# A change to a kernel

A Trainium2 kernel in raw Bass. Each change is traced through the code before it is run; then its result is given, and at the end why.

## The inputs

From the reference program:

~~~python
D_MODEL = 1024
BATCH = 1
SEQ = 256
DEPTH = 2
SC_GROUPS = 8
SC_WIDTH = 512
SC_WIDTH_CONV = 3
CF_GROUPS = 8
CF_WIDTH = 512
CF_WIDTH_CONV = 31
EV_IN = 3 * SC_WIDTH + 2 * CF_WIDTH
EV_OUT_IN = SC_WIDTH + CF_WIDTH
LRU_HEADS = 8
LRU_WIDTH = 512
LRU_BLOCK = LRU_WIDTH // LRU_HEADS
LRU_CONV = 4
LRU_C = 8.0
DIL_PATTERNS = ((128, 1), (512, 4), (2048, 16))
N_DIL_GROUPS = len(DIL_PATTERNS)
DIL_HEADS = 4
DIL_HEAD_DIM = 64
DIL_OUT = DIL_HEADS * DIL_HEAD_DIM
DIL_QKV = N_DIL_GROUPS * DIL_OUT
ATTN_BLOCK = 128
OD_IN = 2 * LRU_WIDTH + 3 * DIL_QKV
OD_OUT_IN = LRU_WIDTH + DIL_OUT
D_FF = 2816
FFN_CONV = 3
N_EVEN = (DEPTH + 1) // 2
N_ODD = DEPTH // 2
EPS = 1e-6
N_HEADS = 8
HEAD_DIM = 128
N_KV_HEADS = 2
Q_PER_KV = N_HEADS // N_KV_HEADS
ATTN_WIDTH = N_HEADS * HEAD_DIM
KV_WIDTH = N_KV_HEADS * HEAD_DIM
IDX_HEADS = 8
IDX_DIM = 64
TOPK_MAX = 256
Q_BLOCK = 128
ROPE_THETA = 500000.0
ROPE_FRACTION = 4
SSD_EXPAND = 2
SSD_INNER = SSD_EXPAND * D_MODEL
SSD_GROUPS = 4
def setup_inputs(seed=0):
    out = dict(first_inputs(seed))
    for name, value in second_inputs(seed + 1).items():
        if name != "x":
            out[name + "_2"] = value
    return out
def setup_inputs(seed=0):
    import zlib
    import numpy as np
    out = dict(_drawn_inputs(seed))
    spreads = {}
    factors = {'ev_cf_conv_b': 2.984,
     'ev_cf_ln_b': 5.711,
     'od_lru_ba': 8.0,
     'od_lru_bx': 8.0,
     'od_q_norm_g': 7.817,
     'od_k_norm_g': 8.0,
     'ffn_conv_b': 5.003,
     'norm_mix_w_2': 2.769,
     'ssd_conv_b_2': 7.348,
     'ssd_norm_w_2': 5.156,
     'norm_ffn_w_2': 3.585,
     'ffn_conv_b_2': 7.187,
     'norm_final_w_2': 8.061,
     'ssd_d_2': 4.177}
    for name, (base, spread) in spreads.items():
        noise = np.random.default_rng([zlib.crc32(name.encode()), seed]).standard_normal(out[name].shape)
        drawn = base * np.exp(spread * noise) if base else spread * noise
        out[name] = __import__('jax').numpy.asarray(drawn.astype(out[name].dtype))
    for name, factor in factors.items():
        out[name] = (out[name] * factor).astype(out[name].dtype)
    return out
~~~

## The kernel

This version passes the check below. Parts that the changes do not touch are left out, as marked.

~~~python
from contextlib import ExitStack
import numpy as np
import concourse.bass as bass
from concourse import mybir
F32 = mybir.dt.float32
F32R = mybir.dt.float32r
BF16 = mybir.dt.bfloat16
ALU = mybir.AluOpType
ACT = mybir.ActivationFunctionType
AX_X = mybir.AxisListType.X
P = 128
T = 256
D = 1024
DC = D // P
RING = 4
WSLOTS = 3
ROUND_AHEAD, SPLIT_AHEAD = 3, 2
KC = 8
HALF = KC * P
WIDE = 2 * T
# ... lines 21 to 24 left out
NC4 = SC // P
# ... lines 26 to 29 left out
DIL_G, DIL_H, DIL_D = 3, 4, 64
DIL_W = DIL_G * DIL_H * DIL_D
FF = 2816
FC = FF // P
DOWN_GROUPS = ((0, 8), (8, 8), (16, 6))
HID = 14
UP_CHUNKS = range(HID), range(HID, FC)
# ... lines 37 to 43 stand in the diff
XCH = XI // P
SH, SG, SN = 32, 4, 128
XBC = XI + 2 * SG * SN
XBC_CH = XBC // P
SSD_TAPS = 4
ROPE_THETA, ROPE_FRACTION = 500000.0, 4
IN_SPLITS = (NH * HD, NKV * HD, NKV * HD, IH * ID, ID, IH, XI, XBC, SH, D, D)
FIRST = [("ev_cf", 4), ("ev_sc", 4), ("ev_b", 2), ("ev_out", 4),
# ... lines 52 to 58 stand in the diff
    where = {}
    for name, n in stages:
        where[name] = at
        at += n
    return where, at
AT, SECOND_AT = starts(FIRST, 0)
AT2, END2 = starts(SECOND, SECOND_AT)
PER_LAYER = END2 - SECOND_AT
# ... lines 67 to 72 stand in the diff
    return [depth(stage, n) for stage, count in FIRST for n in range(count)] + 2 * layer
DEPTH_OF = depths()
def columns(parts):
    where, at = {}, 0
    for name, n in parts:
        where[name] = at
# ... lines 79 to 84 left out
    ("fw0", FFN_TAPS * FC), ("fb0", FC), ("fw1", FFN_TAPS * FC), ("fb1", FC), ("final_g", DC)])
PCOL2, P_LAYER = columns([
    ("mix_g", DC), ("ffn_g", DC), ("ssd_w", SSD_TAPS * XBC_CH), ("ssd_b", XBC_CH), ("ssd_norm", XCH),
    ("ssd_d", XCH), ("dt_bias", 1), ("a_log", 1), ("fw", FFN_TAPS * 2 * FC), ("fb", 2 * FC)])
# ... lines 89 to 95 stand in the diff
class Semaphores:
    pass
class Slab:
    def __init__(self, sems, number):
        self.sems, self.number = sems, number
        self.bank, self.use = number % RING, number // RING
        self.slot, self.turn = number % WSLOTS, number // WSLOTS
        self.depth = DEPTH_OF[number]
        self.width = self.depth * P
    def ahead(self, by):
        return Slab(self.sems, self.number + by) if self.number + by < SLABS else None
# ... lines 107 to 111 left out
    def wait_used(self, eng, half):
        if self.number >= WSLOTS:
            eng.wait_ge(self.sems.lin_done, 2 * (self.number - WSLOTS) + half + 1)
    def wait_hi(self, eng, half):
        eng.wait_ge(self.sems.w_hi, 2 * self.number + half + 1)
    def wait_split(self, eng, half):
        eng.wait_ge(self.sems.w_lo[half], self.number + 1)
    def wait_bank_free(self, eng):
        if self.number >= RING:
            eng.wait_ge(self.sems.bank_free[self.bank], self.use)
    def wait_done(self, eng):
        eng.wait_ge(self.sems.lin_done, 2 * (self.number + 1))
    def wait_released(self, eng):
        eng.wait_ge(self.sems.bank_free[self.bank], self.use + 1)
# ... lines 126 to 136 left out
def build(nc, dram):
    ctx = ExitStack()
    with ctx:
        def sb(name, shape, dtype=F32):
            return ctx.enter_context(nc.sbuf_tensor(name, shape, dtype))
        def psum(name, shape):
            return ctx.enter_context(nc.psum_tensor(name, shape, F32))
        def sem(name):
            return ctx.enter_context(nc.semaphore(name))
# ... lines 146 to 151 left out
        s.lin_done = sem("lin_done")
# ... lines 153 to 179 left out
        s.y_sc_lo = sem("y_sc_lo")
        s.u_lo = sem("u_lo")
# ... lines 182 to 199 left out
        s.ln_mean = sem("ln_mean")
        s.ln_diff = sem("ln_diff")
        s.ln_sq = sem("ln_sq")
        s.ln_var = sem("ln_var")
# ... lines 204 to 206 left out
        s.u_ready = sem("u_ready")
# ... lines 208 to 239 left out
        s.rope_in = sem("rope_in")
        s.rope_done = sem("rope_done")
        s.dt_abs = sem("dt_abs")
        s.dt_e = sem("dt_e")
# ... lines 244 to 324 left out
        def hid_parts(layer, c, n=1):
# ... lines 326 to 341 left out
        small = sb("small", [P, 64])
        sqf = sq[:, :, :].rearrange("p c t -> p (c t)")
        lin = [psum(f"lin{i}", [P, 2, T]) for i in range(RING)]
        stat = psum("stat", [P, 2 * T])
        logit = psum("logit", [P, 4, T])
# ... lines 347 to 354 left out
        first_two = logit[:, :, :].rearrange("p (n h) t -> p n h t", h=2)
        zz = cut(36, 8).rearrange("p (b c) t -> p b c t", b=4)
        prod = cut(34, 2)
        zeros = sb("zeros", [P, T])[:, :]
# ... lines 359 to 374 left out
        q2, k2, v2, qi2, ki2 = cut(0, 8), cut(8, 2), cut(10, 2), cut(12, 4), cut(57, 2)
        xbc = cut(17, XBC_CH)
# ... lines 377 to 386 left out
        dscr = sq[:, 4:8, :]
# ... lines 388 to 397 left out
        def const(name, n=P):
            return cst[:, CCOL[name]:CCOL[name] + n]
        def pcol(name, n=0):
            return par[:, PCOL[name] + n, :]
        def pcol2(l, name, n=0):
            return par[:, P_FIRST + PCOL2[name] + l * P_LAYER + n, :]
        def slab_at(stage, n, l=None):
            return Slab(s, AT[stage] + n if l is None else AT2[stage] + l * PER_LAYER + n)
        def slabs(stage, body, l=None):
# ... lines 407 to 429 left out
        def take_over(eng, stage, half, l=None):
# ... lines 431 to 433 left out
        MERGED = (8, 9, 10, 11, 12, 13, 0, 1)
# ... lines 435 to 437 left out
        def stage_released(eng, stage, l=None):
# ... lines 439 to 442 left out
        block = ctx.enter_context(nc.Block())
# ... lines 444 to 478 left out
        def _(pool):
# ... lines 480 to 509 left out
            def opening(stage, layer, l=None):
                take_over(pool, stage, 1, l)
                for n in range(COUNT[stage]):
                    split_lo(pool, slab_at(stage, n, l).ahead(SPLIT_AHEAD), 0)
                    split_lo(pool, slab_at(stage, n, l).ahead(SPLIT_AHEAD), 1)
                    if n == 0:
                        scaled_lo(MIXER_OPENING[layer], scaled_set(layer))
            def weights(stage, l=None, both=False):
                def body(slab, n, j):
                    split_lo(pool, slab.ahead(SPLIT_AHEAD), 0)
                    if both:
                        split_lo(pool, slab.ahead(SPLIT_AHEAD), 1)
                if both:
                    take_over(pool, stage, 1, l)
                slabs(stage, body, l)
            def ffn(f, n, l=None):
# ... lines 526 to 534 left out
                def up(off, count):
                    def body(slab, n, j):
                        hi, lo = ffn_parts(layer, n)
# ... lines 538 to 540 left out
                        lo_part(pool, lo, prod[:, j % 2:j % 2 + 1, :], hi).then_inc(s.hid_split, 1)
# ... lines 542 to 564 left out
            ffn(0, 2)
            opening("od_lru", 1)
            weights("od_qk", both=True)
            weights("od_v", both=True)
# ... lines 569 to 576 stand in the diff
                    later = slab.ahead(SPLIT_AHEAD)
                    later.wait_split(pool, 1)
                    split_lo(pool, later, 0)
                slabs("xbc", paired_weights, l)
                for u in range(4):
# ... lines 582 to 585 left out
                    raw = acc[:, u % 2, :, :].rearrange("p c (a b) -> p (c a) b", b=P)
                    pool.wait_ge(s.da_out, 4 * l + u + 1)
                    a_hi, a_lo = raw_set(2 + l)
                    pool.tensor_copy(a_hi[out], raw).then_inc(s.a_hi, 1)
                    pool.wait_ge(s.a_hi, 4 * l + u + 1)
                    lo_part(pool, a_lo[out], raw, a_hi[out]).then_inc(s.a_lo, 1)
# ... lines 592 to 594 left out
                def bn_add(g):
                    pool.wait_ge(s.bn_sq, SG * l + g + 1)
                    part = group_squares(g)
                    pool.tensor_tensor(part[:, 0:2, :], part[:, 0:2, :], part[:, 2:4, :], ALU.add).then_inc(s.bn_pre, 1)
# ... lines 599 to 616 left out
        def _(pe):
# ... lines 618 to 621 left out
            def h_op(layer):
                return [tuple(part[:, c, :] for part in scaled_set(layer)) for c in range(DC)]
# ... lines 624 to 627 left out
            def paired_halves(slab, n, pairs, wait_chunk):
# ... lines 629 to 637 left out
                for k in range(last + 1):
                    if wait_chunk is not None:
# ... lines 640 to 646 left out
                mm.then_inc(s.lin_done, 1)
# ... lines 648 to 652 left out
                mm.then_inc(s.lin_done, 1)
            def hid_op(layer, chunks=range(KC)):
                return [tuple(part[:, 0, :] for part in hid_parts(layer, c)) for c in chunks]
            def tile_of(slab, half, k):
                part = slice(k * P, (k + 1) * P)
                return w_hi[slab.slot][:, half, part], w_lo[slab.slot][:, half, part]
            def slab_products(slab, rhs, waits=(None, None), between=None):
                slab.wait_bank_free(pe)
                wait_chunk, wait_rest = waits
                for half in range(2):
                    if half == 1 and between is not None:
                        between()
                    slab.wait_split(pe, half)
                    out = lin[slab.bank][:, half, :]
                    w = [tile_of(slab, half, k) for k in range(len(rhs))]
                    last = len(rhs) - 1
                    if half == 0 and wait_rest is not None:
                        for k, chunk in enumerate(rhs):
                            wait_chunk(k)
                            nc.tensor.matmul(out, w[k][0], chunk[0], start=(k == 0), stop=False)
                            nc.tensor.matmul(out, w[k][1], chunk[0], start=False, stop=False)
                        for k, chunk in enumerate(rhs):
                            wait_rest(k)
                            mm = nc.tensor.matmul(out, w[k][0], chunk[1], start=False, stop=(k == last))
                    else:
                        for k, chunk in enumerate(rhs):
                            if half == 0 and wait_chunk is not None:
# ... lines 680 to 685 stand in the diff
                slab.wait_split(pe, 1)
                for t in range(2):
                    if t == 1 and between is not None:
                        between()
                    out = lin[slab.bank][:, t, :].rearrange("p (a b) -> p a b", a=2)
# ... lines 691 to 695 left out
                mm.then_inc(s.lin_done, 2)
            def wide_products(stage, n, l, tokens, first=True, last=True, wait_chunk=None, between=None):
                slab = slab_at(stage, n, l)
                for half in range(2):
# ... lines 700 to 702 left out
                    for i in range(2):
                        chunk = tokens[2 * half + i]
                        if wait_chunk is not None:
# ... lines 706 to 712 left out
                    mm.then_inc(s.lin_done, 1)
# ... lines 714 to 719 left out
            def products(stage, rhs, l=None, waits=no_waits):
                slabs(stage, lambda slab, n, j: slab_products(slab, rhs, waits if n == 0 else no_waits), l)
# ... lines 722 to 735 left out
            def late_part(slab, rhs, chunks, last, wait_chunk, halves=(0, 1), first=0):
                for half in halves:
                    for k in chunks:
                        if half == 0:
                            wait_chunk(k)
                        mm = passes(lin[slab.bank][:, half, :], tile_of(slab, half, k), rhs[k],
                                    k == first and half == 0, k == last and half == 1)
                    if last in chunks:
                        mm.then_inc(s.lin_done, 1)
# ... lines 745 to 750 left out
                def wait_hi(k):
                    pe.wait_ge(s.h_hi, DC * n + k + 1)
                def wait_lo(k):
                    half = DC // 2
                    if k < half:
                        pe.wait_ge(s.h_lo_p, half * n + k + 1)
                    else:
                        pe.wait_ge(s.h_lo_v, half * n + k - half + 1)
                return wait_hi, wait_lo
            def gained_products(slab, operand, n):
                wait_hi, wait_lo = normed(n)
                def wait_chunk(c):
                    wait_hi(c)
                    wait_lo(c)
                late_products(slab, operand, DC - 2, wait_chunk)
                norm_mean(n)
            def scaled_number(number):
                def wait_hi(k):
                    pe.wait_ge(s.n_hi, DC * number + k + 1)
                def wait_lo(k):
                    half = DC // 2
                    if k < half:
                        pe.wait_ge(s.n_lo_p, half * number + k + 1)
                    else:
                        pe.wait_ge(s.n_lo_v, half * number + k - half + 1)
                return wait_hi, wait_lo
            def scaled(layer):
                return scaled_number(MIXER_OPENING[layer])
# ... lines 779 to 832 left out
            def first_products(rhs):
                wait_hi, wait_lo = normed(0)
                for half in range(2):
# ... lines 836 to 850 left out
                    mm.then_inc(s.lin_done, 1)
# ... lines 852 to 856 left out
            for n in (2, 3):
                slab_products(slab_at("ev_cf", n), h_op(0), scaled(0) if n == 2 else no_waits)
# ... lines 859 to 866 left out
            def ln_mean():
                pe.wait_ge(s.loaded_later, 64)
                for i, c in enumerate(CF_ORDER):
                    pe.wait_ge(s.cf_out, i + 1)
                    mm = nc.tensor.matmul(stat[:, 0:T], const("mean512"), cf_acc[:, c, :], start=(i == 0), stop=(i == NC4 - 1))
                mm.then_inc(s.ln_mean, 1)
            def ln_var():
                for k in range(NC4):
                    if k % 2 == 0:
                        pe.wait_ge(s.ln_sq, k // 2 + 1)
                    mm = nc.tensor.matmul(tr[:, 0:T], const("mean512"), sq[:, k, :],
# ... lines 878 to 910 stand in the diff
            ffn(0, 1)
            gained_products(slab_at("od_lru", 0), raw_op(1), 2)
            slab_products(slab_at("od_lru", 1), raw_op(1))
            for n in (2, 3):
                slab_products(slab_at("od_lru", n), h_op(1), scaled(1) if n == 2 else no_waits)
# ... lines 916 to 939 left out
            def at_logits(u):
                head, t = u // 2, u % 2
                lo = 64 * (head % 2)
# ... lines 943 to 949 left out
            def at_transposes(u):
# ... lines 951 to 956 left out
                for b in range(DIL_G * (t + 1)):
                    where = tr[:, b * P:b * P + P] if b < 4 else stat[:, T + (b - 4) * P:T + (b - 3) * P]
                    mm = nc.tensor.transpose(where, score[:, u % 2, b * P:b * P + P], ident)
                mm.then_inc(s.at_tr, 1)
            def at_values(u):
                head, t = u // 2, u % 2
                lo, nb = 64 * (head % 2), DIL_G * (t + 1)
# ... lines 964 to 990 left out
            for u in range(1, UNITS):
                if u + 2 == 4:
                    slab_at("od_qk", 5).wait_released(pe)
                if u in BESIDE:
                    half, k = BESIDE.index(u) // 2, BESIDE.index(u) % 2 * (NC4 // 2)
                    late_part(od_out[0], out_operand, range(k, k + NC4 // 2), OUT_LAST, wait_out_chunk, (half,))
# ... lines 997 to 1001 left out
            late_part(od_out[1], out_operand, range(NC4), OUT_LAST, wait_out_chunk)
            for slab in od_out[0:2]:
                late_part(slab, out_operand, range(NC4, OUT_LAST + 1), OUT_LAST, wait_out_chunk)
            closing(od_out[2:4], out_operand, None)
# ... lines 1006 to 1012 stand in the diff
                        pe.wait_ge(s.rope_done, 8 * l + 3)
                    else:
# ... lines 1015 to 1026 stand in the diff
                    mm = nc.tensor.transpose(tr[:, t * IH:(t + 1) * IH], dscr[WI_AT:WI_AT + IH, 2, t * P:t * P + P],
                                             ident[WI_AT:WI_AT + IH, WI_AT:WI_AT + IH])
                mm.then_inc(s.wi_tr, 1)
                for n in range(4):
                    slab_products(slab_at("q", n, l), operand)
# ... lines 1032 to 1048 left out
                def xbc_slab(slab, n, j):
# ... lines 1050 to 1052 left out
                    if n == 0:
                        pe.wait_ge(s.rope_done, 8 * l + 8)
# ... lines 1055 to 1066 left out
                def running_sums(c):
                    if c >= 2:
                        pe.wait_ge(s.ssd_exp, SH * l + 2 * c - 2)
                    for i in range(2):
                        head = ident_b[:, 2 * c + i:2 * c + i + 1].to_broadcast([P, P])
# ... lines 1072 to 1188 left out
        def _(act):
            def weights_hi(slab, halves=(0, 1)):
                if slab is None:
                    return
                part = slice(0, slab.width)
                for half in halves:
                    slab.wait_landed(act, half)
                    slab.wait_used(act, half)
                    nc.scalar.activation(w_hi[slab.slot][:, half, part], w_raw[slab.slot][:, half, part], ACT.Copy)\
                        .then_inc(s.w_hi, 1)
            def done(slab):
                slab.wait_done(act)
                weights_hi(slab.ahead(ROUND_AHEAD))
# ... lines 1202 to 1208 left out
            def scaled(number, hi):
                for c in range(DC):
                    written = c if c < DC // 2 else c | 1
                    act.wait_ge(s.n_f32, DC * number + written + 1)
                    nc.scalar.activation(hi[:, c, :], normed_f32(c), ACT.Copy).then_inc(s.n_hi, 1)
# ... lines 1214 to 1287 left out
            first, rest = slice(CCOL["mean1024"], CCOL["mean1024"] + P), slice(CCOL["mean1024"] + P, NCONST)
# ... lines 1289 to 1292 left out
            act.dma_start(cst[:, first], dram["consts"][:, first]).then_inc(s.loaded, 16)
# ... lines 1294 to 1296 left out
            def gained_hi(chunks):
                for c in chunks:
                    act.wait_ge(s.x_loaded[c // 2], 16)
                    nc.scalar.activation(raw_set(0)[0][:, c, :], x[:, c, :], ACT.Identity, scale=pcol("mix_g0", c)).then_inc(s.h_hi, 1)
# ... lines 1301 to 1315 left out
            norm_root(0)
            weights_hi(Slab(s, 2))
            act.dma_start(cst[:, rest], dram["consts"][:, rest]).then_inc(s.loaded_later, 16)
# ... lines 1319 to 1333 stand in the diff
                nc.scalar.activation(cf_sig[:, n, :], out_of(slab, n, 1), ACT.Sigmoid).then_inc(s.cf_sig, 1)
            opening("ev_cf", 0, cf_gate)
            for n in (2, 3):
                done(slab_at("ev_cf", n))
# ... lines 1338 to 1342 left out
            def shifted_copies():
                slab_at("ev_cf", CF_DVE).wait_released(act)
                for j in range(2):
                    of = slice(64 * j, 64 * j + 64)
                    act.dma_start(cf_two[0:64, j, :], u_pad[of, CF_DVE, :]).then_inc(s.cf_shifted, 16)
                    act.dma_start(cf_two[64:P, j, 0:T + 29], u_pad[of, CF_DVE, 1:T + 30]).then_inc(s.cf_shifted, 16)
# ... lines 1349 to 1351 left out
            def sc_copy(n):
# ... lines 1353 to 1355 left out
                nc.scalar.activation(sc_x[:, n, :], lin[slab.bank][:, 1, :], ACT.Copy).then_inc(s.bank_free[slab.bank], 1)
# ... lines 1357 to 1363 left out
            for c in CF_ORDER:
# ... lines 1365 to 1370 left out
                nc.scalar.activation(cf_acc[:, c, :], logit[:, c, :] if c < CF_DVE else tr[:, 0:T], ACT.Identity,
                                     bias=pcol("cf_b", c)).then_inc(s.cf_out, 1)
# ... lines 1373 to 1377 left out
            act.wait_ge(s.ln_var, 1)
# ... lines 1379 to 1444 left out
            def at_exp(u):
                n = DIL_G * (u % 2 + 1) * P
                act.wait_ge(s.at_max, u + 1)
                nc.scalar.activation(score[:, u % 2, 0:n], score[:, u % 2, 0:n], ACT.Exp,
                                     bias=small[:, 16 + u:17 + u], accum_out=small[:, 24 + u:25 + u]).then_inc(s.at_exp, 1)
            def at_copy(u):
                n = DIL_G * (u % 2 + 1) * P
                act.wait_ge(s.at_tr, u + 1)
                first = min(n, 4 * P)
# ... lines 1454 to 1457 left out
            def at_result(u):
                head, t = u // 2, u % 2
                lo = 64 * (head % 2)
# ... lines 1461 to 1484 left out
            ffn(1, 4, lambda c: pcol2(0, "mix_g", c))
            act.wait_ge(s.loaded_later, 64)
            for i in range(3):
# ... lines 1488 to 1507 stand in the diff
                    done(slab_at("q", n, l))
                    rectified(n)
                slab = slab_at("v", 0, l)
                done(slab)
                nc.scalar.activation(v2[:, :, :], lin[slab.bank][:, :, :], ACT.Copy).then_inc(s.bank_free[slab.bank], 1)
                def da_exp(u):
                    n = (u // 2 + 1) * P
                    act.wait_ge(s.da_max, 4 * l + u + 1)
                    for i in range(QPK):
                        ins = nc.scalar.activation(da_score[u % 2][:, i, 0:n], da_score[u % 2][:, i, 0:n], ACT.Exp,
                                                   bias=small[:, 16 + i:17 + i], accum_out=small[:, 24 + i:25 + i])
                    ins.then_inc(s.da_exp, 1)
                def xbc_silu(n):
                    slab_at("xbc", n, l).wait_released(act)
                    nc.scalar.activation(xbc[:, 2 * n:2 * n + 2, :], acc[:, n % 2, :, :], ACT.Silu).then_inc(s.xbc_silu, 1)
                def xbc_conv(slab, n, j):
                    slab.wait_done(act)
                    if n == 1:
                        act.wait_ge(s.dt_chain, DT_LINKS * (l + 1))
                        nc.scalar.activation(cum_parts[0:SH, :], dtb[0:SH, 2, :], ACT.Copy).then_inc(s.cum_hi, 1)
                    if n == 3:
                        act.wait_ge(s.dt_tr, l + 1)
                        nc.scalar.activation(neg_cum_sb[:, :], tr[:, 2 * SH:4 * SH], ACT.Copy, scale=-1.0)
                        nc.scalar.activation(dt_tok_sb[:, :], tr[:, 0:4 * SH], ACT.Copy).then_inc(s.dt_tok, 1)
                    if n >= 2:
                        act.wait_ge(s.xbc_silu, 12 * l + n - 1)
                    for i in range(2):
                        ins = nc.scalar.activation(acc[:, j % 2, i, :], lin[slab.bank][:, i, :], ACT.Identity,
                                                   bias=pcol2(l, "ssd_b", 2 * n + i),
                                                   scale=pcol2(l, "ssd_w", 3 * XBC_CH + 2 * n + i))
# ... lines 1538 to 1546 left out
                def ssd_decay(c):
                    act.wait_ge(s.ssd_seg, XCH * l + c + 1)
                    for head in (2 * c, 2 * c + 1):
                        nc.scalar.activation(decay[:, head % 4, 0:T], logit[:, head % 4, :], ACT.Exp, bias=neg_cum[:, 0, head:head + 1])
                        nc.scalar.activation(decay[:, head % 4, T:T + P], decay[:, head % 4, T:T + P], ACT.Exp,
                                             bias=neg_cum[:, 1, head:head + 1]).then_inc(s.ssd_exp, 1)
# ... lines 1553 to 1632 left out
        def _(dve):
# ... lines 1634 to 1647 left out
            def opening(stage, layer, gain, l=None):
                normalise(2 * layer, MIXER_OPENING[layer], *scaled_set(layer), gain)
                for i in range(2):
                    slab = slab_at(stage, 0, l).ahead(i) if i else slab_at(stage, 0, l)
                    slab.wait_done(dve)
                    tt(first_two[:, i, :, :], lin[slab.bank][:, :, :], std[:, 0, 0:T].unsqueeze(1).to_broadcast([P, 2, T]),
                       ALU.mult).then_inc(s.bank_free[slab.bank], 1)
            def weights(slab, halves=(1,)):
                for half in halves:
                    split_lo(dve, slab.ahead(SPLIT_AHEAD), half)
# ... lines 1658 to 1932 left out
            stt(lru_m[:, :, :], lru_m[:, :, :], 1.0, lru_th[:, :, :], ALU.add, ALU.mult).then_inc(s.lru_m2, 1)
# ... lines 1934 to 1950 left out
            tt(lru_hs[:, :, :], lru_hs[:, :, :], lru_gate[:, :, :], ALU.mult).then_inc(s.lru_y, 1)
# ... lines 1952 to 1964 left out
            dve.wait_ge(s.att_hi, 1)
            lo_part(nc.vector, raw_set(1)[1][:, NC4:NC4 + 2, :], acc[:, 0, :, :], raw_set(1)[0][:, NC4:NC4 + 2, :]).then_inc(s.att_lo, 1)
            take_over(dve, "od_out", 1)
# ... lines 1968 to 2001 stand in the diff
                        dve.wait_ge(s.dt_e, l + 1)
                        softplus_ratio(ch, mag, (adt, cum))
                    elif n < 3:
# ... lines 2005 to 2012 left out
                def index_scores(t, half):
# ... lines 2014 to 2018 left out
                    for i in range(4):
                        head, rel = 4 * half + i, ix_rel[:, b, 2 * (i % 2) + i // 2, 0:n]
# ... lines 2021 to 2027 left out
                def top_eights(t, rounds):
                    n = (t + 1) * P
                    for r in rounds:
                        now = ix_sc[:, 0, 0:n] if r == 0 else ix_w[:, (r - 1) % 2, 0:n]
                        ix.link(nc.vector.max(small[:, 0:8], now))
                        ix.link(nc.vector.match_replace(ix_w[:, r % 2, 0:n], small[:, 0:8], now, TAKEN))
                def selection(t):
                    n = (t + 1) * P
                    last = ix_w[:, (TOPK // 8 - 1) % 2, 0:n]
# ... lines 2037 to 2050 stand in the diff
                        top_eights(0, range(0, rounds // 2))
                    else:
                        weights(slab_at("v", 0, l))
                        top_eights(0, range(rounds // 2, rounds))
# ... lines 2055 to 2057 left out
                def da_mask(u):
# ... lines 2059 to 2068 left out
                    nc.vector.tensor_reduce(small[:, 16:20], sc4, AX_X, ALU.max, negate=True).then_inc(s.da_max, 1)
# ... lines 2070 to 2206 left out
                def merged_rest(b):
                    dve.wait_ge(s.merged_hi, 4 * l + b + 1)
                    hi, lo = hid_parts(2 + l, MERGED[2 * b], 2)
                    stt(lo, merged_in[b], 0.5, hi.bitcast(F32), ALU.mult, ALU.subtract).then_inc(s.merged_lo, 1)
                def merge(i):
# ... lines 2212 to 2219 left out
                    for t in range(2):
                        wide_bank("ps", 4 + 2 * i, t, l).wait_released(dve)
                        tt(merged[:, t, part], merged[:, t, part], parts[t], ALU.add).then_inc(s.merged_tok, 1)
# ... lines 2223 to 2246 left out
def constants():
    c = np.zeros((P, NCONST), np.float32)
    dil = np.zeros((P, NDIL), np.float32)
    def put(name, a):
        c[:a.shape[0], CCOL[name]:CCOL[name] + a.shape[1]] = a
    put("ident", np.eye(P))
# ... lines 2253 to 2272 stand in the diff
        seen = [(k <= q) & (q - k <= w) & ((q - k) % d == 0) for w, d in DIL]
        dil[:, DIL_AT[t]:DIL_AT[t] + DIL_G * n] = np.concatenate([np.where(m, 0.0, NEG)[rows, :n] for m in seen], axis=1)
        put(f"causal{t}", np.where(k <= q, 0.0, NEG)[rows, :n])
    put("halves", np.tile(np.eye(P // 2), (2, 1)))
    after = (k >= q).astype(np.float32)
    put("tril", np.concatenate([after[0:P, :], after[P:, P:]], axis=1))
    return c, dil
def slab_of(w, cols):
    kc = w.shape[0] // P
    w = w.reshape(kc, P, w.shape[1])
    halves = [[np.ascontiguousarray(w[:, :, c[h * P:(h + 1) * P]].transpose(1, 0, 2)).reshape(P, -1) for h in range(2)]
              for c in cols]
    return np.stack([np.stack(h, axis=1) for h in halves])
def tile(n, at=0):
    return np.arange(at + n * P, at + n * P + P)
def pair(a, b, at=0, at_b=None):
    return np.concatenate([tile(a, at), tile(b, at if at_b is None else at_b)])
def pairs(n, at=0):
    return [pair(2 * j, 2 * j + 1, at) for j in range(n // 2)]
def rotary_rows(dim):
    half = dim // ROPE_FRACTION // 2
    rest = np.arange(2 * half, dim)
    split = dim // 2 - half
    return np.concatenate([np.arange(half), rest[:split]]), np.concatenate([np.arange(half, 2 * half), rest[split:]])
def head_rows(first, n):
    lower, upper = rotary_rows(HD)
    return [np.concatenate([first + h * HD + part for h in (2 * j, 2 * j + 1) for part in (lower, upper)])
# ... lines 2300 to 2306 stand in the diff
    out = []
    rows = w.shape[0] // halves
    for p in range(halves):
        for first in range(0, w.shape[1], WIDE):
            for k in range(0, rows, 4 * P):
                at = p * rows + k
                block = w[at:at + 4 * P, first:first + WIDE].reshape(2, 2, P, WIDE)
# ... lines 2314 to 2318 left out
        part = slab_of(w[c0 * P:(c0 + n) * P], pairs(DC))
# ... lines 2320 to 2325 left out
    taps, half = w.shape[0] + 1, P // 2
# ... lines 2327 to 2331 left out
def kernel(**inputs):
# ... lines 2333 to 2346 left out
    for f in range(2):
        both = np.concatenate([i["ffn_w_gate"][f], i["ffn_w_up"][f]], axis=1)
# ... lines 2349 to 2351 left out
    at = np.cumsum((0,) + IN_SPLITS)
    stages = {name: [] for name, _ in SECOND}
    for l in range(2):
# ... lines 2355 to 2365 stand in the diff
        stages["v"].append(slab_of(w, pairs(2, at[2])))
        stages["xbc"].append(slab_of(w, pairs(XBC_CH, at[7])))
        stages["z"].append(slab_of(w, pairs(XCH, at[6])))
        stages["gates"].append(wide_slabs(w[:, at[9]:], 1))
# ... lines 2370 to 2372 left out
        for part, name in zip(UP_CHUNKS, ("upA", "upB")):
# ... lines 2374 to 2379 left out
    first = [i["mix_norm_g"][0], i["ffn_norm_g"][0], i["mix_norm_g"][1], i["ffn_norm_g"][1], i["ev_sc_conv_w"][0],
# ... lines 2381 to 2393 left out
    for n, w in enumerate((i["od_lru_wa"][0], i["od_lru_wx"][0])):
        for head in range(8):
            lo = 64 * (head % 2)
# ... lines 2397 to 2405 left out
~~~

## The check

Each version is built for the chip and then run in the instruction-level simulator with its race detector on. The run must end, and the outputs must be finite and agree with the reference within bounds. A version can fail by a data race, a semaphore race, a deadlock, NaN or inf, wrong values, a read of memory that it has not written, or a refusal by the build. The simulator fills memory that was never written with NaN and refuses most reads of bytes that still belong to an earlier tile.

## Change 1, to the kernel above

~~~diff
--- before.py
+++ after.py
@@ -37,7 +37,7 @@
 UP_A, UP_B = HID, FC - HID
 NH, HD, NKV = 8, 128, 2
 QPK = NH // NKV
-WI_AT = 64
+WI_AT = 32
 IH, ID = 8, 64
 TOPK = min(256, T // 4)
 XI = 2048
@@ -52,7 +52,7 @@
          ("upA0", UP_A), ("dnA0", 4), ("upB0", UP_B), ("dnB0", 8),
          ("od_lru", 4), ("od_qk", 6), ("od_v", 3), ("od_out", 4),
          ("upA1", UP_A), ("dnA1", 4), ("upB1", UP_B), ("dnB1", 8)]
-SECOND = [("kidtwi", 1), ("qi", 2), ("k", 1), ("q", 4), ("v", 1), ("xbc", 12), ("z", 8),
+SECOND = [("qi", 2), ("kidtwi", 1), ("k", 1), ("q", 4), ("v", 1), ("xbc", 12), ("z", 8),
           ("gates", 8), ("pa", 4), ("ps", 8), ("out", 4),
           ("upA", UP_A), ("dnA", 4), ("upB", UP_B), ("dnB", 8)]
 def starts(stages, at):
@@ -67,6 +67,8 @@
 SLABS = SECOND_AT + 2 * PER_LAYER
 COUNT = dict(FIRST + SECOND)
 def depth(stage, n):
+    if stage == "kidtwi":
+        return KC // 2
     return 6 if stage == "od_out" or (stage[:3] == "dnB" and n >= 4) else KC
 def depths():
     layer = [depth(stage, n) for stage, count in SECOND for n in range(count)]
@@ -89,7 +91,7 @@
 NPARAM = P_FIRST + 2 * P_LAYER
 CCOL, NCONST = columns([
     ("ident", P), ("mean1024", P), ("mean512", P), ("mean64", P),
-    ("cos_attn", T), ("sin_attn", T), ("cos_idx", T), ("cos_ki", T), ("sin_idx", T), ("sin_ki", T),
+    ("cos_attn", T), ("sin_attn", T), ("cos_idx", T), ("sin_idx", T),
     ("causal0", P), ("causal1", T), ("tril", T + P), ("halves", P // 2)])
 DIL_AT = (0, DIL_G * P)
 NDIL = DIL_G * (P + T)
@@ -569,8 +571,8 @@
             residual("od_out", 3)
             ffn(1, 4)
             for l in range(2):
-                opening("kidtwi", 2 + l, l)
-                weights("qi", l, both=True)
+                opening("qi", 2 + l, l)
+                weights("kidtwi", l, both=True)
                 for stage in ("k", "q", "v"):
                     weights(stage, l)
                 def paired_weights(slab, n, j):
@@ -680,6 +682,24 @@
                                 wait_chunk(k)
                             mm = passes(out, w[k], chunk, k == 0, k == last)
                     mm.then_inc(s.lin_done, 1)
+            def one_half_products(slab, rhs, waits):
+                wait_hi, wait_lo = waits
+                out = lin[slab.bank][:, 0, :]
+                slab.wait_bank_free(pe)
+                for k in range(KC):
+                    half, at = k // slab.depth, k % slab.depth
+                    if at == 0:
+                        slab.wait_split(pe, half)
+                    w = tile_of(slab, half, at)
+                    wait_hi(k)
+                    nc.tensor.matmul(out, w[0], rhs[k][0], start=(k == 0), stop=False)
+                    nc.tensor.matmul(out, w[1], rhs[k][0], start=False, stop=False)
+                for k in range(KC):
+                    half, at = k // slab.depth, k % slab.depth
+                    wait_lo(k)
+                    mm = nc.tensor.matmul(out, tile_of(slab, half, at)[0], rhs[k][1], start=False, stop=(k == KC - 1))
+                    if at == slab.depth - 1:
+                        mm.then_inc(s.lin_done, 1)
             def slab_tokens(slab, layer, between=None):
                 slab.wait_bank_free(pe)
                 slab.wait_split(pe, 0)
@@ -878,33 +898,22 @@
                                           start=(k == 0), stop=(k == NC4 - 1))
                 mm.then_inc(s.ln_var, 1)
             for n in range(COUNT["ev_sc"]):
-                slab_products(slab_at("ev_sc", n), h_op(0))
+                slab_products(slab_at("ev_sc", n), h_op(0), between=ln_mean if n == 3 else None)
                 if n == 2:
                     cf_products()
-            ln_mean()
             for n in range(COUNT["ev_b"]):
-                slab_products(slab_at("ev_b", n), h_op(0))
-                if n == 0:
-                    ln_var()
+                slab_products(slab_at("ev_b", n), h_op(0), between=ln_var if n == 0 else None)
             def wait_mixed(k):
-                pe.wait_ge(s.y_sc_lo, 1)
-            def gated_chunks(slab, operand, halves):
-                for half in halves:
-                    out = lin[slab.bank][:, half, :]
-                    for k in range(NC4, KC):
-                        w = tile_of(slab, half, k)
-                        pe.wait_ge(s.u_ready, k - NC4 + 1)
-                        nc.tensor.matmul(out, w[0], operand[k][0], start=(k == NC4 and half == 0), stop=False)
-                        nc.tensor.matmul(out, w[1], operand[k][0], start=False, stop=False)
-                    for k in range(NC4, KC):
-                        pe.wait_ge(s.u_lo, k - NC4 + 1)
-                        nc.tensor.matmul(out, tile_of(slab, half, k)[0], operand[k][1], start=False, stop=False)
+                if k < NC4:
+                    pe.wait_ge(s.y_sc_lo, 1)
+                else:
+                    pe.wait_ge(s.u_lo, k - NC4 + 1)
             ev_out = [slab_at("ev_out", j) for j in range(4)]
             for slab in ev_out[0:2]:
                 slab.wait_bank_free(pe)
                 for half in range(2):
                     slab.wait_split(pe, half)
-                gated_chunks(slab, hid_op(0), range(2))
+                late_part(slab, hid_op(0), range(NC4, KC), NC4 - 1, wait_mixed, first=NC4)
             for slab in ev_out[0:2]:
                 late_part(slab, hid_op(0), range(NC4), NC4 - 1, wait_mixed, first=NC4)
             closing(ev_out[2:4], hid_op(0), None)
@@ -1006,7 +1015,7 @@
             ffn(1, 3)
             def layer(l):
                 operand, raw = h_op(2 + l), raw_op(2 + l)
-                gained_products(slab_at("kidtwi", 0, l), raw, 4 + 2 * l)
+                gained_products(slab_at("qi", 0, l), raw, 4 + 2 * l)
                 def index_products(b):
                     t, half = b // 2, b % 2
                     if b == 0:
@@ -1015,12 +1024,13 @@
                         pe.wait_ge(s.ix_rel, 4 * l + b)
                     for i in range(4):
                         head = 4 * half + i
+                        lo = ID * (head % 2)
                         mm = nc.tensor.matmul(logit[:, 2 * (i % 2) + i // 2, 0:(t + 1) * P],
-                                              qi2[:, head // 2, t * P:t * P + P],
-                                              ki2[:, head % 2, 0:(t + 1) * P], start=True, stop=True)
+                                              qi2[lo:lo + ID, head // 2, t * P:t * P + P],
+                                              ki2[lo:lo + ID, 0, 0:(t + 1) * P], start=True, stop=True)
                     mm.then_inc(s.ix_mm, 1)
-                slab_products(slab_at("qi", 0, l), raw)
-                slab_products(slab_at("qi", 1, l), operand, scaled(2 + l))
+                slab_products(slab_at("qi", 1, l), raw)
+                one_half_products(slab_at("kidtwi", 0, l), operand, scaled(2 + l))
                 slab_products(slab_at("k", 0, l), operand)
                 pe.wait_ge(s.rope_in, l + 1)
                 for t in range(2):
@@ -1319,15 +1329,17 @@
             act.dma_start(cst[:, 0:P], dram["consts"][:, 0:P]).then_inc(s.loaded_later, 16)
             act.dma_start(gate_w[:, :, :], dram["gate_w"]).then_inc(s.loaded_later, 16)
             act.dma_start(dil, dram["dil"]).then_inc(s.loaded_later, 16)
-            def opening(stage, layer, evict, l=None):
+            def opening(stage, layer, evict=None, l=None):
                 first, second = slab_at(stage, 0, l), slab_at(stage, 0, l).ahead(1)
                 done(first)
                 scaled(MIXER_OPENING[layer], scaled_set(layer)[0])
-                first.wait_released(act)
-                evict(first, 0)
+                if evict is not None:
+                    first.wait_released(act)
+                    evict(first, 0)
                 done(second)
-                second.wait_released(act)
-                evict(second, 1)
+                if evict is not None:
+                    second.wait_released(act)
+                    evict(second, 1)
             def out_of(slab, n, half):
                 return first_two[:, n, half, :] if n < 2 else lin[slab.bank][:, half, :]
             def cf_gate(slab, n):
@@ -1488,20 +1500,20 @@
                 rows = slice(i * SH, (i + 1) * SH)
                 nc.scalar.activation(ident_b[rows, :], ident[rows, rows], ACT.Copy)
             def layer(l):
-                def step_input(slab, n):
-                    if n == 0:
-                        nc.scalar.activation(dscr[0:WI_AT + IH, 2, :], first_two[0:WI_AT + IH, 0, 1, :], ACT.Identity,
-                                             bias=pcol2(l, "dt_bias")[0:WI_AT + IH, :]).then_inc(s.rope_in, 1)
-                opening("kidtwi", 2 + l, step_input, l)
+                opening("qi", 2 + l, None, l)
                 nc.scalar.activation(small[0:SH, 40:41], pcol2(l, "a_log")[0:SH, :], ACT.Exp).then_inc(s.a_exp, 1)
-                act.wait_ge(s.dt_abs, l + 1)
-                nc.scalar.activation(dscr[0:SH, 3, :], dscr[0:SH, 3, :], ACT.Exp, scale=-1.0).then_inc(s.dt_e, 1)
+                slab = slab_at("kidtwi", 0, l)
+                slab.wait_done(act)
+                nc.scalar.activation(dscr[0:WI_AT + IH, 2, :], lin[slab.bank][0:WI_AT + IH, 0, :], ACT.Identity,
+                                     bias=pcol2(l, "dt_bias")[0:WI_AT + IH, :]).then_inc(s.rope_in, 1)
+                weights_hi(slab.ahead(ROUND_AHEAD))
                 def rectified(b):
                     n = (b // 2 + 1) * P
                     act.wait_ge(s.ix_mm, 4 * l + b + 1)
                     nc.scalar.activation(ix_rel[:, b, :, 0:n], logit[:, :, 0:n], ACT.Relu).then_inc(s.ix_rel, 1)
-                done(slab_at("qi", 1, l))
                 done(slab_at("k", 0, l))
+                act.wait_ge(s.dt_abs, l + 1)
+                nc.scalar.activation(dscr[0:SH, 3, :], dscr[0:SH, 3, :], ACT.Exp, scale=-1.0).then_inc(s.dt_e, 1)
                 act.wait_ge(s.wi_tr, l + 1)
                 nc.scalar.activation(small[:, 42:58], tr[:, 0:2 * IH], ACT.Copy).then_inc(s.wi_copied, 1)
                 for n in range(4):
@@ -1968,34 +1980,36 @@
             add_residual("od_out", None, 3)
             ffn(1, 4)
             def layer(l):
-                opening("kidtwi", 2 + l, lambda c: pcol2(l, "mix_g", c), l)
+                opening("qi", 2 + l, lambda c: pcol2(l, "mix_g", c), l)
                 rope_unit = [0]
-                def rope(out, slab, cos, sin):
-                    r, part = rope_unit[0], stat[:, :].rearrange("p (c t) -> p c t", t=T)
-                    raw = first_two[:, r, :, :] if r < 2 else lin[slab.bank]
-                    slab.wait_done(dve)
-                    lower, upper = slice(0, P // 2), slice(P // 2, P)
-                    tt(out, raw[:, :, :], cos, ALU.mult)
+                def rope(out, slab, cos, sin, block, rows=slice(0, P), copy=None):
+                    r, part = rope_unit[0], stat[:, :].rearrange("p (c t) -> p c t", t=T)[:, 0:out.shape[1], :]
+                    raw = first_two[:, r, :, :] if r < 2 else lin[slab.bank][:, 0:out.shape[1], :]
+                    if r < 2:
+                        slab.wait_released(dve)
+                    else:
+                        slab.wait_done(dve)
+                    tt(out[rows, :, :], raw[rows, :, :], cos[rows, :, :], ALU.mult)
                     if r:
                         dve.wait_ge(s.rope_done, 8 * l + r)
                     rope_unit[0] += 1
-                    for to, of in ((lower, upper), (upper, lower)):
-                        ins = tt(part[to, :, :], raw[of, :, :], sin[of, :, :], ALU.mult)
+                    for at in range(rows.start, rows.stop, 2 * block):
+                        lower, upper = slice(at, at + block), slice(at + block, at + 2 * block)
+                        for to, of in ((lower, upper), (upper, lower)):
+                            ins = tt(part[to, :, :], raw[of, :, :], sin[of, :, :], ALU.mult)
                     if r < 2:
                         ins.then_inc(s.rope_part, 1)
                         dve.wait_ge(s.rope_part, 2 * l + r + 1)
                     else:
                         ins.then_inc(s.bank_free[slab.bank], 1)
                         slab.wait_released(dve)
-                    tt(out, out, part, ALU.add).then_inc(s.rope_done, 1)
-                def tables(which):
-                    return [const(f"{f}_{which}", T).unsqueeze(1).to_broadcast([P, 2, T]) for f in ("cos", "sin")]
+                    if copy is not None:
+                        tt(out[copy, :, :], out[rows, :, :], part[rows, :, :], ALU.add)
+                    tt(out[rows, :, :], out[rows, :, :], part[rows, :, :], ALU.add).then_inc(s.rope_done, 1)
+                def tables(which, chunks=2):
+                    return [const(f"{f}_{which}", T).unsqueeze(1).to_broadcast([P, chunks, T]) for f in ("cos", "sin")]
                 dt, adt, cum = (dtb[0:SH, i, :] for i in range(3))
                 arg, mag = dscr[0:SH, 2, :], dscr[0:SH, 3, :]
-                dve.wait_ge(s.rope_in, l + 1)
-                stt(mag, arg, -1.0, arg, ALU.mult, ALU.max).then_inc(s.dt_abs, 1)
-                rope(ki2[:, :, :], slab_at("kidtwi", 0, l),
-                     *[const(f"{f}_idx", 2 * T).rearrange("p (c t) -> p c t", t=T) for f in ("cos", "sin")])
                 ch = Chain(dve, s.dt_chain, DT_LINKS * l)
                 def step_sizes(n):
                     if n == 0:
@@ -2037,14 +2051,17 @@
                     ix.link(ts(sel[:, t, 0:n], last, TAKEN / 2, NEG, ALU.is_gt, ALU.mult))
                     ix.link(tt(sel[:, t, 0:n], sel[:, t, 0:n], const(f"causal{t}", n), ALU.add))
                 for n in range(2):
-                    rope(qi2[:, 2 * n:2 * n + 2, :], slab_at("qi", n, l), *tables("idx"))
+                    rope(qi2[:, 2 * n:2 * n + 2, :], slab_at("qi", n, l), *tables("idx"), ID // 2)
+                dve.wait_ge(s.rope_in, l + 1)
+                stt(mag, arg, -1.0, arg, ALU.mult, ALU.max).then_inc(s.dt_abs, 1)
+                rope(ki2[:, 0:1, :], slab_at("kidtwi", 0, l), *tables("idx", 1), ID // 2, slice(ID, P), slice(0, ID))
                 take_over(dve, "k", 1, l)
                 weights(slab_at("k", 0, l))
-                rope(k2[:, :, :], slab_at("k", 0, l), *tables("attn"))
+                rope(k2[:, :, :], slab_at("k", 0, l), *tables("attn"), HD // 2)
                 rounds = TOPK // 8
                 for n in range(4):
                     weights(slab_at("q", n, l))
-                    rope(q2[:, 2 * n:2 * n + 2, :], slab_at("q", n, l), *tables("attn"))
+                    rope(q2[:, 2 * n:2 * n + 2, :], slab_at("q", n, l), *tables("attn"), HD // 2)
                     if n < 2:
                         index_scores(0, n)
                     elif n == 2:
@@ -2253,20 +2270,18 @@
     put("mean1024", np.full((P, P), 1 / 1024))
     put("mean512", np.full((P, P), 1 / 512))
     put("mean64", np.kron(np.eye(2), np.full((64, 64), 1 / 64)))
-    for name, dim, bases in (("attn", HD, (0,)), ("idx", ID, (0, 32))):
+    for name, dim, bases in (("attn", HD, (0,)), ("idx", ID, (0, ID))):
         rot = dim // ROPE_FRACTION
         half = rot // 2
         inv = np.float32(ROPE_THETA) ** (-np.arange(0, rot, 2, dtype=np.float32) / np.float32(rot))
         ang = np.arange(T, dtype=np.float32)[None, :] * inv.astype(np.float32)[:, None]
         cos, sin = np.ones((P, T), np.float32), np.zeros((P, T), np.float32)
         for at in bases:
-            cos[at:at + half] = cos[P // 2 + at:P // 2 + at + half] = np.cos(ang)
-            sin[at:at + half], sin[P // 2 + at:P // 2 + at + half] = np.sin(ang), -np.sin(ang)
+            to = at + dim // 2
+            cos[at:at + half] = cos[to:to + half] = np.cos(ang)
+            sin[at:at + half], sin[to:to + half] = np.sin(ang), -np.sin(ang)
         put(f"cos_{name}", cos)
         put(f"sin_{name}", sin)
-    second = (np.arange(P) % 64 >= 32)[:, None]
-    put("cos_ki", np.where(second, cos, 0))
-    put("sin_ki", np.where(second, sin, 0))
     q, k = np.arange(T)[:, None], np.arange(T)[None, :]
     for t in range(2):
         rows, n = slice(t * P, (t + 1) * P), (t + 1) * P
@@ -2300,7 +2315,7 @@
             for j in range(n // 2)]
 def index_rows(first, n):
     lower, upper = rotary_rows(ID)
-    chunks = [np.concatenate([first + h * ID + part for part in (lower, upper) for h in (2 * c, 2 * c + 1)])
+    chunks = [np.concatenate([first + h * ID + part for h in (2 * c, 2 * c + 1) for part in (lower, upper)])
               for c in range(n // 2)]
     return [np.concatenate(chunks[2 * j:2 * j + 2]) for j in range(n // 4)]
 def wide_slabs(w, halves):
@@ -2355,11 +2370,9 @@
         w = i["w_in_2"][l]
         lower, upper = (at[4] + part for part in rotary_rows(ID))
         dt, wi = np.arange(at[8], at[9]), np.arange(at[5], at[6])
-        unused = 256 - P - SH - IH
-        none = w.shape[1] + np.arange(unused)
-        stages["kidtwi"].append(slab_of(np.concatenate([w, np.zeros((D, unused), np.float32)], axis=1),
-                                        [np.concatenate([lower, none[0:32], upper, none[32:64],
-                                                         dt, lower, wi, none[64:], upper])]))
+        none = np.zeros((D, P - ID - SH - IH), np.float32)
+        small = np.concatenate([w[:, dt], w[:, wi], none, w[:, lower], w[:, upper]], axis=1)
+        stages["kidtwi"].append(small.reshape(1, 2, KC // 2, P, P).transpose(0, 3, 1, 2, 4).reshape(1, P, 2, HALF // 2))
         stages["qi"].append(slab_of(w, index_rows(at[3], IH)))
         stages["q"].append(slab_of(w, head_rows(at[0], NH)))
         stages["k"].append(slab_of(w, head_rows(at[1], NKV)))
~~~

### Trace

1. Inventory, in diff order.
- `WI_AT` goes 64 to 32.
- `SECOND` puts `qi` (2 slabs) before `kidtwi`, and `depth("kidtwi")` becomes 4, so its width is 512.
- `cos_ki` and `sin_ki` leave `cst`.
- Pool: `opening("qi")`, `weights("kidtwi", both=True)`.
- PE: new `one_half_products`; `ln_mean` and `ln_var` move between slab halves; `gated_chunks` is replaced by `late_part`; `qi` uses raw operands; index matmuls use 64 rows.
- ACT: `evict` is optional; `rope_in` now comes from `lin`; `dt_e` is later.
- DVE: `rope` gains block, rows and copy, with a new order.
- Host: tables, `index_rows` and the kidtwi packing.

2. Host packing of kidtwi. Columns are dt 0..31, wi 32..39, zeros 40..63 (128-64-32-8 = 24), lower 64..95, upper 96..127. `rotary_rows(64)` gives 8+24 = 32 rows in each part. The `[1024,128]` array reshapes to (1,2,4,128,128), and the transpose gives (1,P,half,at,col), finally `[1,P,2,512]`. Chunk k is half k//4, at k%4, which is exactly what `one_half_products` indexes. The loader and the final packing are left out; slabs of depth 6 already exist, so variable width is used, but its layout code cannot be checked.

3. Does `one_half_products` keep `lin_done` at two per slab? The second loop increments at k=3 and k=7. At k=3 all hi and lo reads of half 0 have been issued, and matmuls complete in program order, so `wait_used(half 0)` is met correctly. k=7 covers half 1. `start` appears only at k=0 and clears the bank; every later matmul covers the same columns, so it accumulates. `lin[...][:, 1, :]` stays unwritten. Its readers would be `rope`, which slices `0:out.shape[1]` = 0:1, and ACT, which reads index 0. Nobody printed reads half 1.

4. Raw against scaled. DVE `opening("qi")` multiplies slabs 0 and 1 by `std` into `first_two`; PE gives `qi` 0 and 1 `raw`. Slab 2 (kidtwi) uses `operand` with `scaled(2 + l)`, waiting `n_hi` then `n_lo` for every k. The following `k` slab needs no further wait. Scaling is consistent.

5. Weight splits, base number B. Pool at qi0 splits B+2, at qi1 B+3, at kidtwi B+4, both halves, the same three numbers as before. ACT rounds B+3 after qi0, B+4 after qi1, B+5 by `weights_hi(slab.ahead(ROUND_AHEAD))`, B+6 at `done(k)`. DVE then splits half 1 of B+5, whose rounding is earlier. No number is skipped.

6. Waiting cycle at layer start? PE kidtwi needs `n_hi` (ACT `scaled`, after qi0 done) and `n_lo`, neither of which needs kidtwi. ACT increments `rope_in` after kidtwi; DVE waits for it after two ropes that need only their own releases. `dt_abs` follows on DVE before `rope k`; ACT waits for it after `k` is done, and PE's k depends on neither. This finishes.

7. kidtwi's bank is read by ACT rows 0..39 and DVE rows 64..127. The rows lie in different quadrants, and `dve.wait_ge(s.rope_in, l + 1)` also precedes the DVE reads. `bank_free` is incremented once, by the last sine product, after ACT's read. For qi0 and qi1 the opening increments it once each and `r < 2` does not.

8. Rope arithmetic. For qi, `range(0,128,64)` gives pairs 0/32 and 64/96. Tables at bases 0 and 64 have `to = at + 32`, sin positive in the lower and negative in the upper; the lower output is lower·cos - upper·sin. For attn, base 0 and `to` 64 reproduce the old rows. For ki, `rows` is 64..128: one trip, blocks 64 and 96. Each two-input op has one PSUM input and one SBUF input, so the quadrant rule for two SBUF inputs is not touched.

9. The ki copy: `out[0:64] = out[64:128] + part[64:128]`, then the in-place add. The copy reads before the in-place write, in that order. The cosine product is covered by `slab.wait_released(dve)` on a later DVE op. `stat` reuse is covered by `dve.wait_ge(s.rope_done, 8 * l + r)`. PE's `8*l+3` wait now means qi0, qi1 and ki, all three operands.

10. Index matmuls use row tiles 0 and 64. Two row tiles writing one PSUM bank together collide (the Trainium skill, PSUM page). i=0..3 goes to indices 0, 2, 1, 3; each index is 1 KiB, so even heads write the first bank and odd heads the second. Across b the parity stays. The mapping separates the row tiles. Head h sits at rows 64·(h%2) by the new `index_rows`, matching `lo`.

11. Step inputs. ACT writes `dscr[0:40,2,:]` after kidtwi completes, so all `n_hi` and `n_lo` waits and `norm_mean` lie behind it, later than before. wi is transposed from rows 32..39 with `ident[32:40,32:40]`, a legal start. The bias in rows 32..39 must be zero; the host line is left out.

12. Does the earlier `qi2[:, 2:4]` write (slots 14, 15) hit live data? Formerly it waited for the scaled slab to finish; now only for the release of a raw slab. Slots 12 and 13 were already written at that stage, but where `normed_f32` and the scaled set lie is left out. Open.

13. `late_part(..., first=NC4)` on chunks 4..7: start only at k=4 half 0; no increment, since 3 is not in the range. The second call does 0..3 and increments. `u_lo` is a difference against hi, so the hi part precedes it. Half 1 finds cleared bits and overwrites first. Sound.

14. `ln_mean` now runs before half 1 of ev_sc 3, and `ln_var` before half 1 of ev_b 0. If ACT, Pool or DVE waits for all of ev_sc 3 before the last `cf_out`, or for all of ev_b 0 before `ln_sq`, this is a cycle. The printed ACT loop over `CF_ORDER` shows no such wait, but lines 1357 to 1370 and the DVE part are left out. The `between` hook sits before `wait_split(pe, 1)` and skips no increment. Possible deadlock, not shown.

15. Weighing. Counts, releases, table signs, row tiles and bank choice all close. The moved layer-norm matmuls (a hang) and the slots in step 12 (a race) stay open. The riskiest new access is the pair of 64-row index matmuls, closed by `logit[:, 2 * (i % 2) + i // 2, ...]`. The printed lines show no fault, so the forecast is a pass, with a deadlock as the next most likely result.

Verdict before the run: it passes the check (chance of passing: 77 in 100).

### Result

The version passed the check.

## Why change 1 passed

A near version failed with a data race:

~~~text
RaceCondition: Single-core race (core 0)
READ(logit) without proper synchronization with prior op WRITE(logit) which is DVE instruction #777, but this READ is only synchronized with DVE instructions through #776.
Prior Instruction I-19931 : DVE TensorTensor wait:S[lin_done]>=200 out=[dt.float32@logit_set:[[1024, 128], [1, 512]]] in=[dt.float32@lin3_set:[[512, 128], [1, 512]], dt.float32@std_set:[[1024, 128], [0, 2], [1, 256]]] op=AluOpType.mult  update:S[bank_free3]++1
[cut]
~~~

From that version to this one:

~~~diff
--- before.py
+++ after.py
@@ -1986,5 +1986,8 @@
                     r, part = rope_unit[0], stat[:, :].rearrange("p (c t) -> p c t", t=T)[:, 0:out.shape[1], :]
                     raw = first_two[:, r, :, :] if r < 2 else lin[slab.bank][:, 0:out.shape[1], :]
-                    slab.wait_done(dve)
+                    if r < 2:
+                        slab.wait_released(dve)
+                    else:
+                        slab.wait_done(dve)
                     tt(out[rows, :, :], raw[rows, :, :], cos[rows, :, :], ALU.mult)
                     if r:
~~~

The riskiest place is the first read of `first_two`, a view of `logit` in PSUM. In DVE `opening("qi", ...)` the Vector engine writes it with an op that ends in `.then_inc(s.bank_free[slab.bank], 1)`, and the first `rope` reads it back on the same engine. The VectorE page says that DVE order alone does not make a same-engine read-after-write safe; a semaphore does. The line that supplies it is `if r < 2: slab.wait_released(dve)`.

The near version had only `slab.wait_done(dve)`, which waits for PE. Its message names that write: `wait:S[lin_done]>=200` is 2·(99+1), slab 99, and the `FIRST` counts add up to 99, so it is `qi` slab 0 in bank 3, `update:S[bank_free3]++1`. The reader is not named; likely it is the cosine product of the `r` = 0 call.

In the earlier kernel the same `wait_done` was safe. ACT's `step_input` ran after `first.wait_released(act)` and raised `rope_in`, and DVE waited for `rope_in` before its first `rope`. The change passes `None` as `evict`, raises `rope_in` from the `kidtwi` slab, and moves that wait behind both `qi` ropes. For `r` = 1 the `rope_part` wait of the first call already orders the earlier opening write.

The trace in hindsight. The forecast was right. Its reasons leave out the risk that mattered: step 6 mentions "their own releases" only while looking for a cycle, step 7 only counts increments for qi0 and qi1, and step 9 closes other same-engine accesses. Nothing says that `slab.wait_released(dve)` orders the opening's write of `first_two` before `rope` reads it. Step 2 (packing), step 11 (zero bias), step 12 (slots) and step 14 (layer-norm waits) rested on left-out lines, and step 13 took the order of `u_lo` after `u_ready` from such lines. The pass settles the hang doubted in step 14 and the slot race of step 12 in the simulator; neither is settled for the chip.

To carry over. When stages are reordered so that another engine's step no longer stands between a Vector write and a Vector read of the same PSUM bytes, check that an explicit drain or a wait that proves the write complete, such as one on the write's own increment, stands before the first read; a wait for the matmul that fed the write does not cover it.
